# A change to a kernel

A Trainium2 kernel in Tile for eight cores. Each change is traced through the code before it is run; then its result is given, and at the end why.

## The inputs

From the reference program:

~~~python
D_MODEL = 1024
BATCH = 1
SEQ = 256
DEPTH = 2
MOBA_HEADS = 8
MOBA_HEAD_DIM = 64
MOBA_WIDTH = MOBA_HEADS * MOBA_HEAD_DIM
MOBA_BLOCK = 256
MOBA_TOPK = 3
ROPE_THETA = 10000.0
RET_HEADS = 4
RET_QK_DIM = 128
RET_V_DIM = 256
RET_QK_WIDTH = RET_HEADS * RET_QK_DIM
RET_V_WIDTH = RET_HEADS * RET_V_DIM
RET_CHUNK = 256
PEER_N_KEYS = 128
PEER_N_EXPERTS = PEER_N_KEYS * PEER_N_KEYS
PEER_HEADS = 8
PEER_KEY_DIM = 256
PEER_TOPK = 16
PEER_TOKEN_CHUNK = 128
DN_ALPHA = (2.0 * DEPTH) ** 0.25
DN_BETA = (8.0 * DEPTH) ** -0.25
LN_EPS = 1e-5
NEG = -1e30
IN_SIZES = (MOBA_WIDTH, MOBA_WIDTH, MOBA_WIDTH, RET_QK_WIDTH, RET_QK_WIDTH, RET_V_WIDTH, RET_V_WIDTH, D_MODEL, D_MODEL)
IN_WIDTH = sum(IN_SIZES)
SPLIT_POINTS = tuple(int(v) for v in np.cumsum(IN_SIZES)[:-1])
kernel_name = 'hybrid_moba_retnet_peer_deepnorm'
_drawn_inputs = setup_float32
def setup_float32(seed: int = 0) -> dict:
    key = jax.random.key(0)
    ks = jax.random.split(key, 14)
    f32 = jnp.float32
    offsets = np.concatenate([[0], np.cumsum(IN_SIZES)])
    col_scale = np.ones((IN_WIDTH,), np.float32)
    col_scale[offsets[2]:offsets[3]] = DN_BETA
    col_scale[offsets[5]:offsets[6]] = DN_BETA
    x = jax.random.normal(ks[0], (BATCH, SEQ, D_MODEL), f32)
    w_in = jax.random.normal(ks[1], (DEPTH, D_MODEL, IN_WIDTH), f32) * (D_MODEL ** -0.5) * jnp.asarray(col_scale)
    w_moba_out = jax.random.normal(ks[2], (DEPTH, MOBA_WIDTH, D_MODEL), f32) * (MOBA_WIDTH ** -0.5) * DN_BETA
    w_ret_out = jax.random.normal(ks[3], (DEPTH, RET_V_WIDTH, D_MODEL), f32) * (RET_V_WIDTH ** -0.5) * DN_BETA
    w_out = jax.random.normal(ks[4], (DEPTH, D_MODEL, D_MODEL), f32) * (D_MODEL ** -0.5) * DN_BETA
    ln1_g = 1.0 + 0.02 * jax.random.normal(ks[5], (DEPTH, D_MODEL), f32)
    ln1_b = 0.02 * jax.random.normal(ks[6], (DEPTH, D_MODEL), f32)
    peer_w_query = jax.random.normal(ks[7], (DEPTH, D_MODEL, PEER_HEADS * PEER_KEY_DIM), f32) * (D_MODEL ** -0.5)
    peer_sub_keys = jax.random.normal(ks[8], (DEPTH, 2, PEER_N_KEYS, PEER_KEY_DIM // 2), f32) * ((PEER_KEY_DIM // 2) ** -0.5)
    peer_u = jax.random.normal(ks[9], (DEPTH, PEER_N_EXPERTS, D_MODEL), f32) * (D_MODEL ** -0.5)
    peer_v = jax.random.normal(ks[10], (DEPTH, PEER_N_EXPERTS, D_MODEL), f32) * DN_BETA
    ln2_g = 1.0 + 0.02 * jax.random.normal(ks[11], (DEPTH, D_MODEL), f32)
    ln2_b = 0.02 * jax.random.normal(ks[12], (DEPTH, D_MODEL), f32)
    return {'x': x, 'w_in': w_in, 'w_moba_out': w_moba_out, 'w_ret_out': w_ret_out, 'w_out': w_out,
            'ln1_g': ln1_g, 'ln1_b': ln1_b, 'peer_w_query': peer_w_query, 'peer_sub_keys': peer_sub_keys,
            'peer_u': peer_u, 'peer_v': peer_v, 'ln2_g': ln2_g, 'ln2_b': ln2_b}
def setup_float32(seed=0):
    import zlib
    import numpy as np
    out = dict(_drawn_inputs(seed))
    spreads = {}
    factors = {}
    for name, (base, spread) in spreads.items():
        noise = np.random.default_rng([zlib.crc32(name.encode()), seed]).standard_normal(out[name].shape)
        drawn = base * np.exp(spread * noise) if base else spread * noise
        out[name] = __import__('jax').numpy.asarray(drawn.astype(out[name].dtype))
    for name, factor in factors.items():
        out[name] = (out[name] * factor).astype(out[name].dtype)
    return out
def setup_inputs():
    return {k: jnp.asarray(v).astype(jnp.bfloat16) for k, v in setup_float32(0).items()}
~~~

## The kernel

This version passes the check below. Parts that the changes do not touch are left out, as marked.

~~~python
import math
import numpy as np
import ml_dtypes
import concourse.bass as bass
from concourse import mybir
from concourse.kernels.custom_comms import mesh
BF = mybir.dt.bfloat16
F32 = mybir.dt.float32
U16 = mybir.dt.uint16
A = mybir.AluOpType
F = mybir.ActivationFunctionType
X = mybir.AxisListType.X
GROUPS = [list(range(8))]
DEPTH = 2
ALPHA = (2.0 * DEPTH) ** 0.25
# ... lines 16 to 26 left out
def _tables():
# ... lines 28 to 36 left out
    decay = np.where(diff >= 0, np.exp(log_g[:, None, None] * np.maximum(diff, 0.0)), 0.0) * 128 ** -0.5
    mask = np.where(pos[None, :] <= pos[:, None], 0.0, NEG).reshape(2, 128, 256).transpose(1, 0, 2).reshape(128, 512)
    sel = np.zeros((8, 128, 16), np.float32)
    for r in range(8):
        for q in range(16):
            sel[r, r * 16 + q, q] = 1.0
    b = ml_dtypes.bfloat16
    code = [a * 16 + c for a0, a1, n in CANDS for a in range(a0, a1) for c in range(n)]
    ints = np.concatenate([np.arange(128), np.arange(128), np.array(code)]).astype(np.int32)
    small = np.concatenate([np.eye(128), mask, sel.sum(0), np.full((128, 128), 1.0 / 1024.0)], axis=1).astype(b)
    return dict(rope=tab, decay=decay.reshape(4, 2, 128, 256).transpose(0, 2, 1, 3).reshape(4, 128, 512).astype(np.float32),
                sel=sel.astype(b), small=small, ints=np.tile(ints[None], (128, 1)))
def kernel(tc, ins, outs):
    nc = tc.nc
    pid = nc.sync.partition_id()
    pv = nc.vector.partition_id()
    tabs = {k: nc.inline_tensor(v, name="tab_" + k) for k, v in _tables().items()}
    from contextlib import ExitStack
    ET = mybir.EngineType
    with ExitStack() as es:
        cp = es.enter_context(tc.sbuf_pool(name="const", bufs=1))
        wp = es.enter_context(tc.sbuf_pool(name="wts", bufs=1))
        up = es.enter_context(tc.sbuf_pool(name="ustage", bufs=6))
        sp = es.enter_context(tc.sbuf_pool(name="work", bufs=1))
# ... lines 61 to 63 left out
        def mm():
            return pm.tile([128, 512], F32, name="mm")
        def ut():
            return pu.tile([128, 1024], BF, name="ut")
        small = cp.tile([128, 784], BF, name="small")
        ident, mask, selq, onesb = small[:, 0:128], small[:, 128:640], small[:, 640:656], small[:, 656:784]
# ... lines 70 to 79 stand in the diff
                    after(dma, old)
                    break
            recent.append((dma, cost))
            return dma
        xin = [sp.tile([128, 1024], BF, name=f"xin{t}", tag=("P0", "P1")[t]) for t in range(2)]
        for t in range(2):
            nc.sync.dma_start(out=xin[t][:], in_=ins["x"][0].rearrange("(r h i) d -> h r i d", h=2, i=16)[t])
        W = [dict() for _ in range(DEPTH)]
        def load_mixer(l, load):
            w = W[l]
            wi = ins["w_in"][l]
            def cols(c0, n):
                return wi[:, bass.ds(c0, n)].rearrange("(c p) n -> p c n", p=128)
# ... lines 93 to 107 stand in the diff
            load(nc.sync.dma_start(out=g[:, :, 0:128], in_=cols(4608 + pid * 128, 128)), 1.4)
            load(nc.sync.dma_start(out=g[:, :, 128:256], in_=cols(5632 + pid * 128, 128)), 1.4)
        def load_outs(l, load):
            w = W[l]
            ro = wp.tile([128, 8, 128], BF, name="wRO")
            w["RO"] = ro
            load(nc.sync.dma_start(out=ro[:], in_=ins["w_ret_out"][l][:, bass.ds(pid * 128, 128)].rearrange("(c p) n -> p c n", p=128)), 1.4)
            mo = wp.tile([128, 8, 128], BF, name="wMO")
            w["MO"] = mo
            for k in range(2):
                load(nc.sync.dma_start(out=mo[k * 64:(k + 1) * 64], in_=ins["w_moba_out"][l][:, bass.ds(pid * 128, 128)].rearrange("(c p) n -> p c n", p=64)))
            wo = wp.tile([128, 1024], BF, name="wO")
            w["O"] = wo
            load(nc.sync.dma_start(out=wo[:], in_=ins["w_out"][l][bass.ds(pid * 128, 128), :]))
        def load_q(l, gate=None):
            w = W[l]
            wq = wp.tile([128, 8, 256], BF, name="wQ")
            w["Q"] = wq
            for k in range(2):
                paced(nc.sync.dma_start(out=wq[:, 4 * k:4 * k + 4], in_=ins["peer_w_query"][l][k * 512:(k + 1) * 512, bass.ds(pid * 256, 256)].rearrange("(c p) n -> p c n", p=128)), gate=gate if k == 0 else None)
            sk = wp.tile([128, 2, 128], BF, name="wK")
            w["K"] = sk
            paced(nc.sync.dma_start(out=sk[:], in_=ins["peer_sub_keys"][l].rearrange("k p d -> p k d")))
        def load_u(l, k0, k1, gate=None):
            us = W[l].setdefault("U", [])
            for k in range(k0, k1):
                u = up.tile([128, 1024], BF, name="wU")
                us.append(u)
                paced(nc.sync.dma_start(out=u[:], in_=ins["peer_u"][l][k * 128:(k + 1) * 128]), gate=gate if k == k0 else None)
        def load_v(l, k0, k1, gate=None):
            if k0 == 0:
                W[l]["V"] = wp.tile([128, 16, 1024], BF, name="wV")
            for k in range(k0, k1):
                paced(nc.sync.dma_start(out=W[l]["V"][:, k], in_=ins["peer_v"][l][k * 128:(k + 1) * 128]), gate=gate if k == k0 else None)
        def free_load(dma, cost=0):
# ... lines 143 to 163 stand in the diff
        nc.gpsimd.iota(iota16[:], [[1, 16], [0, 16]], base=0, channel_multiplier=0, allow_small_or_imprecise_dtypes=True)
        ones = cp.tile([128, 128], F32, name="ones")
        nc.vector.memset(ones[:], 1.0 / 1024.0)
        scrap = cp.tile([128, 2], F32, name="scrap")
        mhalf = cp.tile([128, 2], F32, name="mhalf")
        nc.vector.memset(mhalf[:], -0.5)
        nc.vector.memset(scrap[:, bass.ds(pv % 2, 1)], 0.0)
        def warm(n, rhs):
            ps = mm()
            for _ in range(n):
                nc.tensor.matmul(ps[:, 0:rhs.shape[-1]], ident, rhs, start=True, stop=True)
        xc = sp.tile([128, 8, 256], BF, name="xc", tag="ohi")
        for t in range(2):
            ps = ut()
            for c in range(8):
# ... lines 179 to 185 stand in the diff
            ps = ut()
            for c in range(8):
                nc.tensor.transpose(ps[:, c * 32:(c + 1) * 32], xown[:, c * 128:(c + 1) * 128], ident[:32, :32])
            nc.vector.tensor_copy(xs0[:].rearrange("p h c i -> p c h i"), ps[:, 0:256].rearrange("p (c h i) -> p c h i", c=8, h=2))
            ps = ut()
            nc.tensor.transpose(ps[:, 0:64], lnrow[:], ident[:64, :64])
            nc.vector.tensor_copy(ln[:], ps[:, 0:64])
            gains = ln[:].rearrange("p (n g) -> p n g", n=2)[:, :, 0:16]
            nc.vector.tensor_scalar(out=gains, in0=gains, scalar1=C2, scalar2=None, op0=A.mult)
        def lnpar(which, l):
            o = which * 16 + l * 8
            return ln[:, o:o + 8]
        def transpose_keys(l):
            ps = ut()
            for k in range(2):
                nc.tensor.transpose(ps[:, k * 128:(k + 1) * 128], W[l]["K"][:, k], ident)
            kt = wp.tile([128, 2, 128], BF, name="wKT")
            W[l]["KT"] = kt
            nc.scalar.copy(kt[:].rearrange("p k e -> p (k e)"), ps[:, 0:256])
        todo = []
        def fill(n, engines="a"):
            for k in range(n):
                if not todo:
                    return
                l, i = todo.pop(0)
                if i == 0:
                    W[l]["UT"] = wp.tile([128, 8, 16, 128], BF, name="wUT")
                ps = ut()
                for c in range(8):
                    nc.tensor.transpose(ps[:, c * 128:(c + 1) * 128], W[l]["U"][i][:, c * 128:(c + 1) * 128], ident)
                src = ps[:].rearrange("p (c e) -> p c e", c=8)
                (nc.vector.tensor_copy if engines[k % len(engines)] == "v" else nc.scalar.copy)(W[l]["UT"][:, :, i], src)
# ... lines 218 to 221 left out
        def mixer(l, xt, xall, xs):
# ... lines 223 to 225 left out
            t12s = [sp.tile([128, 2, 384], BF, name=f"t12_{t}", tag=f"P{t}") for t in range(2)]
            th = sp.tile([128, 2, 128], F32, name="th", tag="tky0")
            qkT = sp.tile([128, 2, 256], BF, name="qkT")
            mqk = sp.tile([64, 2, 256], BF, name="mqk")
# ... lines 230 to 268 stand in the diff
                nc.scalar.activation(th[:, t], bps[t][:, 320:448], F.Tanh, scale=0.5)
                nc.vector.scalar_tensor_tensor(out=sg[:, t], in0=th[:, t], scalar=1.0, in1=bps[t][:, 320:448], op0=A.add, op1=A.mult)
            mS, mp, mz, mdg, mpt, mpT = ([None] * 2 for _ in range(6))
            def scores(t):
                mS[t] = S = mm()
                nc.tensor.matmul(S[:, 0:256], mqk[:, 0, t * 128:(t + 1) * 128], mqk[:, 1, :], start=True, stop=False)
                nc.tensor.matmul(S[:, 0:256], ident, mask[:, t * 256:(t + 1) * 256], start=False, stop=True)
            def expo(t):
                n = 256
                nm = sp.tile([128, 1], F32, name=f"nm{t}")
                nc.vector.tensor_reduce(out=nm[:], in_=mS[t][:, 0:n], axis=X, op=A.max, negate=True)
                mp[t] = sp.tile([128, 256], BF, name=f"p{t}")
                mz[t] = sp.tile([128, 1], F32, name=f"z{t}")
                nc.scalar.activation(mp[t][:, 0:n], mS[t][:, 0:n], F.Exp, bias=nm[:], accum_out=mz[t][:])
            def diag(t):
                rz = sp.tile([128, 1], F32, name=f"rz{t}")
                nc.vector.reciprocal(rz[:], mz[t][:])
                mdg[t] = sp.tile([128, 128], BF, name=f"dg{t}")
                nc.vector.tensor_scalar(out=mdg[t][:], in0=ident, scalar1=rz[:], scalar2=None, op0=A.mult)
            def probs(t):
                mpt[t] = pt = mm()
                for k in range(2):
                    nc.tensor.matmul(pt[:, k * 128:(k + 1) * 128], mp[t][:, k * 128:(k + 1) * 128], mdg[t][:], start=True, stop=True)
                mpT[t] = sp.tile([128, 256], BF, name=f"pT{t}")
                nc.scalar.copy(mpT[t][:], pt[:, 0:256])
# ... lines 294 to 297 left out
            def ret_scores():
                sps = mm()
                for m in range(2):
                    nc.tensor.matmul(sps[:, m * 256:(m + 1) * 256], qkT[:, 1, m * 128:(m + 1) * 128], qkT[:, 0, :], start=True, stop=True)
                return sps
            def ret_decay(sps):
                sv = sps[:].rearrange("p (m c) -> p m c", m=2)
                for t in range(2):
                    cs = slice(t * 128, (t + 1) * 128)
                    nc.vector.tensor_tensor(out=sT[:, :, cs], in0=sv[:, :, cs], in1=decay[:, :, cs], op=A.mult)
            mv = sp.tile([128, 2, 2], F32, name="mv")
            yps = [None] * 2
            def ret_y(t):
                yps[t] = yp = mm()
                for m in range(2):
                    nc.tensor.matmul(yp[:, 0:256], sT[:, m, t * 128:(t + 1) * 128], vv[:, m, 0:256], start=(m == 0), stop=(m == 1))
            def ret_stats(t):
                st = sp.tile([128, 6], F32, name=f"st{t}")
                nc.vector.bn_stats(st[:], yps[t][:, 0:256])
                nc.vector.bn_aggr(mv[:, t], st[:])
            rs = sp.tile([128, 2], F32, name="rs")
            def ret_rs():
                ve = sp.tile([128, 2], F32, name="ve")
                nc.vector.tensor_scalar(out=ve[:], in0=mv[:, :, 1], scalar1=EPS, scalar2=None, op0=A.add)
                nc.gpsimd.tensor_tensor(out=rs[:], in0=ve[:], in1=mhalf[:], op=A.pow)
            def ret_norm():
                yr0s = []
                for t in range(2):
                    yr0 = sp.tile([128, 128], F32, name=f"yr0{t}")
                    yr0s.append(yr0)
                    nc.vector.scalar_tensor_tensor(out=yr0[:], in0=yps[t][:, bass.ds((pv % 2) * 128, 128)], scalar=mv[:, t, 0:1], in1=sg[:, t], op0=A.subtract, op1=A.mult)
                psT = ut()
                for t in range(2):
# ... lines 331 to 337 stand in the diff
                    gp[0] = mm()
                last = None
                for c in range(8):
# ... lines 341 to 436 stand in the diff
                for n in range(2):
                    op = mm()
# ... lines 439 to 451 stand in the diff
            def bi_(a):
                return a.unsqueeze(2).to_broadcast([128, H, 8, 16])
            def bc_(a):
                return a.unsqueeze(1).unsqueeze(3).to_broadcast([128, H, 8, 16])
# ... lines 456 to 467 stand in the diff
            e2 = sps[:, 32:32 + n].rearrange("p (h i) -> p h i", h=H)
            nc.tensor.matmul(sps[:, 0:n], ones[:], part[:].rearrange("p h i -> p (h i)"), start=True, stop=True)
            for c in range(8):
                nc.tensor.matmul(sps[:, 32:32 + n], onesb, sq[:, :, c, :], start=(c == 0), stop=(c == 7))
# ... lines 472 to 476 left out
            nc.vector.tensor_tensor(out=y[:], in0=a[:], in1=a[:], op=A.mult)
            nc.vector.scalar_tensor_tensor(out=v[:], in0=e2, scalar=EPS, in1=y[:], op0=A.add, op1=A.subtract)
            nc.vector.tensor_tensor(out=d[:], in0=z, in1=bi_(a[:]), op=A.subtract)
            nc.vector.tensor_scalar(out=y[:].bitcast(I32), in0=v[:].bitcast(I32), scalar1=-0.5, scalar2=float(0x5f3759df), op0=A.mult, op1=A.add)
            nc.vector.tensor_tensor(out=a[:], in0=y[:], in1=y[:], op=A.mult)
            nc.vector.tensor_tensor(out=a[:], in0=a[:], in1=v[:], op=A.mult)
            nc.vector.tensor_tensor(out=d[:], in0=d[:], in1=bc_(lnpar(gi, l)), op=A.mult)
            nc.vector.scalar_tensor_tensor(out=a[:], in0=a[:], scalar=K1, in1=a[:], op0=A.add, op1=A.mult)
            nc.vector.scalar_tensor_tensor(out=y[:], in0=a[:], scalar=K0, in1=y[:], op0=A.add, op1=A.mult)
            nc.vector.tensor_tensor(out=d[:], in0=d[:], in1=bi_(y[:]), op=A.mult)
# ... lines 487 to 494 stand in the diff
            v = sp.tile([128, 2, 16], F32, name=f"tv{p}")
            nc.vector.scalar_tensor_tensor(out=ky[:].bitcast(I32), in0=Ss[p][:, 0:256].bitcast(I32), scalar=-128, in1=ints[:, 0:256], op0=A.bitwise_and, op1=A.bitwise_or)
            yield
# ... lines 498 to 503 left out
            yield
            cd = sp.tile([128, NC], F32, name=f"tcd{p}")
            o = 0
            for a0, a1, n in CANDS:
                m = (a1 - a0) * n
                nc.vector.tensor_tensor(out=cd[:, o:o + m].rearrange("p (a b) -> p a b", b=n), in0=v[:, 0, a0:a1].unsqueeze(2).to_broadcast([128, a1 - a0, n]),
                                        in1=v[:, 1, 0:n].unsqueeze(1).to_broadcast([128, a1 - a0, n]), op=A.add)
                o += m
            nc.vector.scalar_tensor_tensor(out=cd[:].bitcast(I32), in0=cd[:].bitcast(I32), scalar=-256, in1=ints[:, 256:256 + NC], op0=A.bitwise_and, op1=A.bitwise_or)
            yield
# ... lines 514 to 520 left out
            yield
# ... lines 522 to 540 left out
            pay = sp.tile([128, 16, 3], BF, name=f"tpay{p}")
# ... lines 542 to 559 left out
        def peer(l, zt, finish, following=None):
            w = W[l]
            zt, fetch = zt
            x = sp.tile([128, 2, 8, 16], F32, name="xs")
# ... lines 564 to 576 left out
            xa = sp.tile([128, 2, 8, 16], F32, name="xa")
# ... lines 578 to 583 left out
            def query(p, k, src, first):
                for c in range(8):
                    ins_ = nc.tensor.matmul(qps[p][k][:, 0:128], w["Q"][:, c, k * 128:(k + 1) * 128], src[:, :, p, c, :],
                                            start=(first and c == 0), stop=(not first and c == 7))
                return ins_
            def split_hi(p, k):
                nc.scalar.copy(qh[:, k, p], qps[p][k][:, 0:128])
            def split_lo(p, k):
                nc.vector.tensor_tensor(out=ql[:, k, p], in0=qps[p][k][:, 0:128], in1=qh[:, k, p], op=A.subtract)
            def search(p):
                S = mm()
                for k in range(2):
                    for i, src in enumerate((qh, ql)):
                        nc.tensor.matmul(S[:, k * 128:(k + 1) * 128], src[:, k, p], w["KT"][:, k], start=(i == 0), stop=(i == 1))
# ... lines 598 to 604 left out
            def hidden(i):
                if i % 2 == 0:
                    hps[0] = mm()
# ... lines 608 to 611 left out
                if i % 2 == 1:
                    pend.append((i, hp))
            query(0, 0, xh, True)
# ... lines 615 to 621 stand in the diff
                split_lo(0, k)
            query(1, 1, xh, True)
            query(1, 0, xl, False)
# ... lines 625 to 628 left out
            def steps(g, n):
                for _ in range(n):
                    if next(g, 0) == 0:
# ... lines 632 to 636 left out
            steps(tops[0], 2)
            for k in range(2):
                split_lo(1, k)
# ... lines 640 to 646 stand in the diff
                steps(tops[0], 5 if i == 2 else 99)
                hidden(i)
                if i >= 5:
# ... lines 650 to 652 left out
            def spread(p):
                ai = pays[p]
                kp = mm()
                for s in range(3):
                    nc.tensor.matmul(kp[:, s * 16:(s + 1) * 16], ai[:, :, :, s].rearrange("p h k -> p (h k)"), sel[:], start=True, stop=True)
# ... lines 658 to 664 stand in the diff
                yield
                for b in range(4):
                    def bq(s):
                        return ijg[:, s, 4 * b:4 * b + 4].unsqueeze(1).to_broadcast([128, 128, 4])
                    nc.vector.tensor_tensor(out=ohi[:, b], in0=iotaj[:], in1=bq(0), op=A.is_equal)
                    nc.vector.tensor_tensor(out=ohj[:, b], in0=iotaj[:], in1=bq(1), op=A.is_equal)
                    nc.vector.tensor_tensor(out=ohi[:, b], in0=ohi[:, b], in1=bq(2), op=A.mult)
                    wpz = mm()
                    for q in range(4):
                        nc.tensor.matmul(wpz[:, q * 128:(q + 1) * 128], ohj[:, b, :, q], ohi[:, b, :, q], start=True, stop=True)
                    nc.scalar.copy(ws[:, :, 4 * b:4 * b + 4].rearrange("p i q -> p q i"), wpz[:].rearrange("p (q i) -> p q i", q=4))
                    if b == 3:
# ... lines 677 to 679 left out
                        if p == 0 and l + 1 < DEPTH:
                            load_u(l + 1, 0, 6)
                    yield
            spreads = [spread(0), spread(1)]
            next(spreads[0])
            for b in range(4):
                if b < 3:
                    hidden(early + b)
                    if l == 0 and b < 2:
                        fill(1)
                next(spreads[0])
                if b != 2:
                    flush()
            steps(tops[1], 99)
            for i in range(early + 3, 16):
                hidden(i)
            flush()
            gv = G[:].rearrange("p i (r h q) -> p i r h q", r=8, h=2)
            xo = sp.tile([128, 2, 8, 16], F32, name="xo")
            hio = sp.tile([128, 2, 16, 8], BF, name="hio")
# ... lines 700 to 702 left out
            def gated(p):
                P = sp.tile([128, 16, 128], BF, name=f"P{p}")
                Ps.append(P)
                for i4 in range(4):
                    sl = slice(i4 * 4, i4 * 4 + 4)
                    gated_ops.append(nc.vector.tensor_tensor(out=P[:, sl].rearrange("p i (r q) -> p i r q", r=8), in0=gv[:, sl, :, p, :],
                                            in1=wrs[p][:, :, sl, :].rearrange("p r i q -> p i r q"), op=A.mult))
            def reduce_(p):
                rc = rc2[:, p]
                fp = mm()
                for c in range(8):
                    first = nc.tensor.matmul(fp[:, c * 16:c * 16 + 16], rc[:, c * 128:(c + 1) * 128], selq, start=True, stop=True)
                zp = sp.tile([128, 1, 8, 16], F32, name=f"zp{p}")
                nc.vector.tensor_tensor(out=zp[:, 0].rearrange("p c i -> p (c i)"), in0=fp[:, 0:128], in1=xa[:, p].rearrange("p c i -> p (c i)"), op=A.add)
                norm = layernorm(zp[:], 1, 2, 3, l, xo[:, p:p + 1], hio[:, p:p + 1].rearrange("p h i c -> p h c i"), f"b{p}", lambda: finish(p, hio))
                next(norm)
                yield first
                yield from norm
            ob2 = sp.tile([128, 2, 1024], BF, name="ob")
            spots = ((0, 4), (0, 9), (0, 12), (0, 15), (1, 2))
            gated(0)
            if l + 1 < DEPTH:
                gates = [gated_ops[0]]
# ... lines 726 to 732 stand in the diff
                if p == 1:
                    gated(1)
                    if l + 1 < DEPTH:
                        nc.scalar.activation(scrap[:], mhalf[:], F.Exp)
                ob = ob2[:, p]
                for n in range(2):
                    op = mm()
                    for i in range(16):
                        if p == 0 and (n, i) in spots:
                            next(spreads[1])
                        if p == 1 and n == 1 and i == 2:
                            red = reduce_(0)
                            next(red)
                        if p == 1 and n == 1 and i == 7:
                            next(red)
                        nc.tensor.matmul(op[:], Ps[p][:, i], w["V"][:, i, n * 512:(n + 1) * 512], start=(i == 0), stop=(i == 15))
# ... lines 749 to 767 stand in the diff
            if p == 0:
                xgs.append(sp.tile([128, 2, 128, 8], BF, name="xg", tag="ohj"))
            xg = xgs[0][:, p]
            allgather(xg.rearrange("p (r i) c -> p r (i c)", r=8), hio[:, p].rearrange("p i c -> p (i c)"), "R p f -> S p R f", "ac"[p])
        def output(p, hio):
# ... lines 773 to 780 left out
            allgather(fa[:, p], fo, "R p f -> S p R f", "ac"[p])
            nc.sync.dma_start(out=outs[0][0].rearrange("(r h i) d -> h i r d", h=2, i=16)[p], in_=fa[:, p])
        todo.extend((0, i) for i in range(16))
# ... lines 784 to 789 stand in the diff
~~~

## The check

Each version is built for the chip and then run in the instruction-level simulator with its race detector on. The run must end, and the outputs must be finite and agree with the reference within bounds. A version can fail by a data race, a semaphore race, a deadlock, NaN or inf, wrong values, a read of memory that it has not written, or a refusal by the build. The simulator fills memory that was never written with NaN and refuses most reads of bytes that still belong to an earlier tile. Tile gives a tile its slot at its first write; tiles of one tag take their slots in the order in which the code first writes them, while other ready work may be reordered; a deadlock over slots is found when the kernel is built. The race detector takes semaphore waits and drains, with what follows from them, as order. Queue order serves between TensorE's matmuls and transposes, except in the row-tile case below; on another engine it does not order a compute instruction's write after an earlier compute instruction's read, whatever the distance. It also counts as data races, when nothing orders them, two engines on one PSUM bank and 32-partition quadrant, reads included; two matmuls from different row tiles of one tiling mode into one bank and quadrant; and two Pool instructions in which different Q7 cores both read or both write the same 16 partitions, the cores being counted from each operand's start partition. A wait on an engine's compute instruction covers its earlier compute instructions. Most reads of SBUF or PSUM bytes last written under another tensor's name are refused, padding included.

## Change 1, to the kernel above

~~~diff
--- before.py
+++ after.py
@@ -70,10 +70,10 @@
         recent = []
         def after(dma, ins):
             tc.add_manual_dep(dma.ins, ins.ins.name, mybir.DependencyInfo(mybir.DependencyClass.Sync, mybir.DependencyReason.DATA), reason="pace")
-        def paced(dma, cost=0.8, gate=None):
+        def paced(dma, cost=0.8, gate=None, window=2.5):
             if gate is not None:
                 after(dma, gate)
-            left = 2.5 - cost
+            left = window - cost
             for old, c in reversed(recent):
                 left -= c
                 if left < 0:
@@ -93,15 +93,17 @@
             a = wp.tile([128, 8, 384], BF, name="wA")
             w["A"] = a
             load(nc.sync.dma_start(out=a[:, :, 0:128], in_=cols(1536 + (pid // 2) * 128, 128)), 1.4)
+            if l == 0:
+                nc.sync.dma_start(out=rope[:].rearrange("p t c -> p (t c)"), in_=tabs["rope"][:, :])
             load(nc.sync.dma_start(out=a[:, :, 128:256], in_=cols(2048 + (pid // 2) * 128, 128)), 1.4)
             load(nc.sync.dma_start(out=a[:, :, 256:320], in_=cols(pid * 64, 64)))
             load(nc.sync.dma_start(out=a[:, :, 320:384], in_=cols(512 + pid * 64, 64)))
-            if l == 0:
-                nc.sync.dma_start(out=rope[:].rearrange("p t c -> p (t c)"), in_=tabs["rope"][:, :])
             b = wp.tile([128, 8, 448], BF, name="wB")
             w["B"] = b
             load(nc.sync.dma_start(out=b[:, :, 0:256], in_=cols(2560 + (pid // 2) * 256, 256)), 1.5)
             load(nc.sync.dma_start(out=b[:, :, 256:320], in_=cols(1024 + pid * 64, 64)))
+            if l == 0:
+                nc.sync.dma_start(out=decay[:].rearrange("p t c -> p (t c)"), in_=tabs["decay"][bass.ds(pid // 2, 1)].rearrange("o p c -> p (o c)"))
             load(nc.sync.dma_start(out=b[:, :, 320:448], in_=cols(3584 + pid * 128, 128)), 1.4)
             g = wp.tile([128, 8, 256], BF, name="wG")
             w["G"] = g
@@ -143,21 +145,18 @@
             return dma
         nc.scalar.dma_start(out=small[:], in_=tabs["small"][:, :])
         rope = cp.tile([128, 2, 288], F32, name="rope")
+        decay = cp.tile([128, 2, 256], F32, name="decay")
         load_mixer(0, free_load)
+        def ahead(dma, cost=0.8):
+            return paced(dma, cost, window=4.5)
+        load_outs(0, ahead)
         xown = sp.tile([32, 1024], BF, name="xown", tag="wsend")
-        nc.sync.dma_start(out=xown[:], in_=ins["x"][0, bass.ds(pid * 32, 32), :])
-        decay = cp.tile([128, 2, 256], F32, name="decay")
-        nc.sync.dma_start(out=decay[:].rearrange("p t c -> p (t c)"), in_=tabs["decay"][bass.ds(pid // 2, 1)].rearrange("o p c -> p (o c)"))
+        ahead(nc.sync.dma_start(out=xown[:], in_=ins["x"][0, bass.ds(pid * 32, 32), :]), 0.2)
         lnrow = cp.tile([64, 128], BF, name="lnrow")
         for i, n in enumerate(("ln1_g", "ln1_b", "ln2_g", "ln2_b")):
-            nc.scalar.dma_start(out=lnrow[i * 16:(i + 1) * 16], in_=ins[n].rearrange("l (c p) -> (l c) p", p=128))
-        load_outs(0, free_load)
+            ahead(nc.sync.dma_start(out=lnrow[i * 16:(i + 1) * 16], in_=ins[n].rearrange("l (c p) -> (l c) p", p=128)), 0.1)
         sel = cp.tile([128, 16], BF, name="sel")
-        nc.sync.dma_start(out=sel[:], in_=tabs["sel"][bass.ds(pid, 1)].rearrange("o p c -> p (o c)"))
         ints = cp.tile([128, 256 + NC], I32, name="ints")
-        nc.sync.dma_start(out=ints[:], in_=tabs["ints"][:, :])
-        load_q(0)
-        load_u(0, 0, 16)
         iotaj = cp.tile([128, 128, 4], BF, name="iotaj")
         nc.gpsimd.iota(iotaj[:], [[1, 128], [0, 4]], base=0, channel_multiplier=0, allow_small_or_imprecise_dtypes=True)
         iota16 = cp.tile([128, 16, 16], BF, name="iota16")
@@ -179,7 +178,7 @@
                 nc.tensor.transpose(ps[:, c * 128:(c + 1) * 128], xin[t][:, c * 128:(c + 1) * 128], ident)
             dst = xc[:, :, t * 128:(t + 1) * 128]
             src = ps[:].rearrange("p (c r) -> p c r", c=8)
-            (nc.vector.tensor_copy if t == 0 else nc.scalar.copy)(dst, src)
+            nc.vector.tensor_copy(dst, src)
         ln = cp.tile([128, 64], F32, name="ln")
         xs0 = sp.tile([128, 2, 8, 16], F32, name="xo")
         def late_setup():
@@ -230,39 +229,43 @@
             sT = sp.tile([128, 2, 256], BF, name="sT")
             pay = sp.tile([128, 384], BF, name="pay")
             aps, bps = [None] * 2, [None] * 2
-            def proj_a(t):
-                aps[t] = ap = mm()
-                for c in range(8):
-                    first = nc.tensor.matmul(ap[:, 0:384], xt(t, c), w["A"][:, c], start=(c == 0), stop=(c == 7))
-                return first
-            def rope_(t):
-                ap, t12 = aps[t], t12s[t]
-                ar = ap[:, 0:256].rearrange("p (b j s) -> p b j s", b=2, s=2)
-                am = ap[:, 256:384].rearrange("p (h s j) -> p h s j", h=2, s=2)
-                def pairs(i):
-                    return t12[:, i, 0:256].rearrange("p (b j s) -> p b j s", b=2, s=2)
+            def proj_a(t, o=0, n=384, c0=0, c1=8):
+                if o == 0 and c0 == 0:
+                    aps[t] = mm()
+                for c in range(c0, c1):
+                    nc.tensor.matmul(aps[t][:, o:o + n], xt(t, c), w["A"][:, c, o:o + n], start=(c == 0), stop=(c == 7))
+            def rope_halves(t):
+                am = aps[t][:, 256:384].rearrange("p (h s j) -> p h s j", h=2, s=2)
                 def halves(i):
-                    return t12[:, i, 256:384].rearrange("p (h s j) -> p h s j", h=2, s=2)
+                    return t12s[t][:, i, 256:384].rearrange("p (h s j) -> p h s j", h=2, s=2)
                 nc.vector.tensor_tensor(out=halves(0), in0=am, in1=rope[:, t, 192:224].unsqueeze(1).unsqueeze(1).to_broadcast([128, 2, 2, 32]), op=A.mult)
                 nc.vector.tensor_tensor(out=halves(1)[:, :, ::-1], in0=am,
                                         in1=rope[:, t, 224:288].rearrange("p (s j) -> p s j", s=2).unsqueeze(1).to_broadcast([128, 2, 2, 32]), op=A.mult)
-                nc.vector.tensor_tensor(out=pairs(0), in0=ar, in1=rope[:, t, 0:64].unsqueeze(1).unsqueeze(3).to_broadcast([128, 2, 64, 2]), op=A.mult)
+            def rope_pairs(t, b0, b1):
+                n = b1 - b0
+                ar = aps[t][:, b0 * 128:b1 * 128].rearrange("p (b j s) -> p b j s", b=n, s=2)
+                def pairs(i):
+                    return t12s[t][:, i, b0 * 128:b1 * 128].rearrange("p (b j s) -> p b j s", b=n, s=2)
+                nc.vector.tensor_tensor(out=pairs(0), in0=ar, in1=rope[:, t, 0:64].unsqueeze(1).unsqueeze(3).to_broadcast([128, n, 64, 2]), op=A.mult)
                 nc.vector.tensor_tensor(out=pairs(1)[:, :, :, ::-1], in0=ar,
-                                        in1=rope[:, t, 64:192].rearrange("p (j s) -> p j s", s=2).unsqueeze(1).to_broadcast([128, 2, 64, 2]), op=A.mult)
-            def rope_sum(t):
-                pm_, pr = mm(), mm()
+                                        in1=rope[:, t, 64:192].rearrange("p (j s) -> p j s", s=2).unsqueeze(1).to_broadcast([128, n, 64, 2]), op=A.mult)
+            def sum_moba(t):
+                pm_ = mm()
                 for b in range(2):
                     for i in range(2):
                         nc.tensor.matmul(pm_[0:64, b * 128:(b + 1) * 128], t12s[t][:, i, 256 + b * 64:320 + b * 64], ident, start=(i == 0), stop=(i == 1))
-                nc.scalar.copy(mqk[:, :, t * 128:(t + 1) * 128], pm_[0:64, 0:256].rearrange("p (b e) -> p b e", b=2))
+                nc.scalar.copy(mqk[:, :, t * 128:(t + 1) * 128], pm_[0:64, 0:256].rearrange("p (b r) -> p b r", b=2))
+            def sum_ret(t):
+                pr = mm()
                 for b in range(2):
                     for i in range(2):
                         nc.tensor.matmul(pr[:, b * 128:(b + 1) * 128], t12s[t][:, i, b * 128:(b + 1) * 128], ident, start=(i == 0), stop=(i == 1))
-                nc.vector.tensor_copy(qkT[:, :, t * 128:(t + 1) * 128], pr[:, 0:256].rearrange("p (b e) -> p b e", b=2))
-            def proj_b(t):
-                bps[t] = bp = mm()
-                for c in range(8):
-                    nc.tensor.matmul(bp[:, 0:448], xt(t, c), w["B"][:, c], start=(c == 0), stop=(c == 7))
+                nc.vector.tensor_copy(qkT[:, :, t * 128:(t + 1) * 128], pr[:, 0:256].rearrange("p (b r) -> p b r", b=2))
+            def proj_b(t, o=0, n=448, c0=0, c1=8):
+                if o == 0 and c0 == 0:
+                    bps[t] = mm()
+                for c in range(c0, c1):
+                    nc.tensor.matmul(bps[t][:, o:o + n], xt(t, c), w["B"][:, c, o:o + n], start=(c == 0), stop=(c == 7))
             def values(t):
                 nc.scalar.copy(vv[:, t], bps[t][:, 0:320])
             def silu(t):
@@ -331,7 +334,7 @@
                     yr = sp.tile([128, 128], BF, name=f"yr{t}")
                     nc.vector.tensor_scalar(out=yr[:], in0=yr0s[t][:], scalar1=rs[:, t:t + 1], scalar2=0.5, op0=A.mult, op1=A.mult)
                     nc.tensor.transpose(psT[:, t * 128:(t + 1) * 128], yr[:], ident)
-                nc.vector.tensor_copy(pay[:, 0:256], psT[:, 0:256])
+                return nc.vector.tensor_copy(pay[:, 0:256], psT[:, 0:256])
             gp = [None]
             def gate(b):
                 if b == 0:
@@ -341,96 +344,111 @@
                     last = nc.tensor.matmul(gp[0][:, b * 256:(b + 1) * 256], w["G"][:, c, b * 128:(b + 1) * 128], xall(c), start=(c == 0), stop=(c == 7))
                 return last
             if l == 0:
-                yield
-                proj_a(0)
-                rope_(0)
-                proj_a(1)
-                rope_(1)
-                rope_sum(0)
-                rope_sum(1)
+                for b in range(2):
+                    for t in range(2):
+                        proj_a(t, b * 128, 128)
+                        rope_pairs(t, b, b + 1)
+                for t in range(2):
+                    proj_a(t, 256, 128)
+                    rope_halves(t)
+                for t in range(2):
+                    sum_moba(t)
+                for t in range(2):
+                    sum_ret(t)
                 scores(0)
                 scores(1)
-                sps = ret_scores()
                 expo(0)
                 expo(1)
-                ret_decay(sps)
-                proj_b(0)
-                diag(0)
-                diag(1)
-                values(0)
-                probs(0)
-                proj_b(1)
-                silu(0)
-                values(1)
-                probs(1)
-            else:
-                proj_a(0)
-                proj_b(0)
-                yield
-                rope_(0)
-                rope_sum(0)
-                values(0)
-                silu(0)
-                first = proj_a(1)
-                load_u(l, 6, 9, first)
-                load_q(l)
-                load_u(l, 9, 16)
-                rope_(1)
-                proj_b(1)
-                silu(1)
-                rope_sum(1)
-                values(1)
                 sps = ret_scores()
-                scores(0)
-                scores(1)
-                ret_decay(sps)
-                expo(0)
-                expo(1)
-            ret_y(0)
-            ret_y(1)
-            gate(0)
-            ret_stats(0)
-            ret_stats(1)
-            ret_rs()
-            if l > 0:
+                for t in range(2):
+                    proj_b(t, 0, 320)
+                    values(t)
                 diag(0)
                 diag(1)
                 probs(0)
                 probs(1)
+                ret_decay(sps)
+                ret_y(0)
+                ret_y(1)
+                for t in range(2):
+                    proj_b(t, 320, 128)
+                    silu(t)
+                ret_stats(0)
+                ret_stats(1)
+                ret_rs()
             else:
+                proj_a(0, c1=4)
+                yield
+                proj_a(0, c0=4)
+                proj_b(0)
+                yield
+                rope_halves(0)
+                rope_pairs(0, 0, 2)
+                sum_moba(0)
+                sum_ret(0)
+                values(0)
+                silu(0)
+                proj_a(1)
+                rope_halves(1)
+                rope_pairs(1, 0, 2)
+                proj_b(1, c1=6)
+                sum_moba(1)
+                sum_ret(1)
+                proj_b(1, c0=6)
+                sps = ret_scores()
+                scores(0)
+                scores(1)
+                values(1)
+                ret_decay(sps)
+                expo(0)
+                expo(1)
                 silu(1)
+                ret_y(0)
+                ret_y(1)
+                gate(0)
+                ret_stats(0)
+                ret_stats(1)
+                ret_rs()
+                diag(0)
+                diag(1)
+                probs(0)
+                probs(1)
             attend(0, mm())
             attend(1, mm())
-            ret_norm()
+            sent = ret_norm()
             ag = sp.tile([128, 8, 384], BF, name="agy", tag="G")
             allgather(ag[:], pay[:], "R p f -> S p R f", "a")
+            if l == 0:
+                paced(nc.sync.dma_start(out=sel[:], in_=tabs["sel"][bass.ds(pid, 1)].rearrange("o p c -> p (o c)")), 0.1, sent)
+                load_u(0, 0, 3)
+                load_q(0)
+                paced(nc.sync.dma_start(out=ints[:], in_=tabs["ints"][:, :]), 0.5)
+                load_u(0, 3, 16)
+                load_v(0, 0, 16)
+                gate(0)
             gate(1)
-            if l == 0:
-                late_setup()
-            transpose_keys(l)
             tg = sp.tile([128, 512], F32, name="tg", tag="wsend")
             nc.scalar.activation(tg[:], gp[0][:], F.Tanh, scale=0.5)
-            xa = sp.tile([128, 2, 8, 16], F32, name="xa")
-            nc.vector.tensor_scalar(out=xa[:], in0=xs[:], scalar1=ALPHA, scalar2=None, op0=A.mult)
-            if l == 0:
-                load_v(0, 0, 16)
-                fill(2, "va")
-            else:
-                fill(4, "va")
-            br = mm()
-            for R in range(8):
-                nc.tensor.matmul(br[:, 0:256], w["RO"][:, R], ag[:, R, 0:256], start=(R == 0), stop=(R == 7))
+            if l > 0:
+                fill(3, "va")
             ba = [mm(), mm()]
             for R in range(8):
                 for t in range(2):
                     nc.tensor.matmul(ba[t][:, 0:128], w["MO"][t * 64:(t + 1) * 64, R], ag[t * 64:(t + 1) * 64, R, 256:384], start=(R == 0), stop=(R == 7))
+            br = [mm(), mm()]
+            for t in range(2):
+                for R in range(8):
+                    nc.tensor.matmul(br[t][:, 0:128], w["RO"][:, R], ag[:, R, t * 128:(t + 1) * 128], start=(R == 0), stop=(R == 7))
             g12 = sp.tile([128, 512], F32, name="g12", tag="wrecv0")
             g1, g2 = g12[:, 0:256], g12[:, 256:512]
             mg = sp.tile([128, 2, 8, 16], BF, name="mg")
-            nc.vector.scalar_tensor_tensor(out=g2, in0=tg[:, 256:512], scalar=1.0, in1=br[:, 0:256], op0=A.add, op1=A.mult)
             for t in range(2):
-                nc.vector.scalar_tensor_tensor(out=g1[:, t * 128:(t + 1) * 128], in0=tg[:, t * 128:(t + 1) * 128], scalar=1.0, in1=ba[t][:, 0:128], op0=A.add, op1=A.mult)
-                nc.vector.tensor_tensor(out=mg[:, t].rearrange("p r i -> p (r i)"), in0=g1[:, t * 128:(t + 1) * 128], in1=g2[:, t * 128:(t + 1) * 128], op=A.add)
+                cs = slice(t * 128, (t + 1) * 128)
+                nc.vector.scalar_tensor_tensor(out=g1[:, cs], in0=tg[:, cs], scalar=1.0, in1=ba[t][:, 0:128], op0=A.add, op1=A.mult)
+            for t in range(2):
+                cs = slice(t * 128, (t + 1) * 128)
+                nc.vector.scalar_tensor_tensor(out=g2[:, cs], in0=tg[:, 256 + t * 128:384 + t * 128], scalar=1.0, in1=br[t][:, 0:128], op0=A.add, op1=A.mult)
+                nc.vector.tensor_tensor(out=mg[:, t].rearrange("p r i -> p (r i)"), in0=g1[:, cs], in1=g2[:, cs], op=A.add)
             ms = sp.tile([128, 2, 1024], BF, name="ms", tag="wsend")
             mr = sp.tile([128, 2, 1024], BF, name="mr", tag="wrecv1")
             for p in range(2):
@@ -439,13 +457,19 @@
                     nc.tensor.matmul(op[:], mg[:, p].rearrange("p r i -> p (r i)"), w["O"][:, n * 512:(n + 1) * 512], start=True, stop=True)
                     (nc.scalar.copy if n == 0 else nc.vector.tensor_copy)(ms[:, p, n * 512:(n + 1) * 512], op[:])
                 alltoall(mr[:, p], ms[:, p], "bc"[p], "R (S q) n -> S (R q) n")
-            fill(3, "vaa")
+            if l == 0:
+                late_setup()
+            transpose_keys(l)
+            xa = sp.tile([128, 2, 8, 16], F32, name="xa")
+            nc.vector.tensor_scalar(out=xa[:], in0=xs[:], scalar1=ALPHA, scalar2=None, op0=A.mult)
+            fill(2, "va")
             zt = sp.tile([128, 2, 8, 16], F32, name="zt")
             def fetch(p):
                 mx = mm()
                 for c in range(8):
-                    nc.tensor.matmul(mx[:, c * 16:c * 16 + 16], mr[:, p, c * 128:(c + 1) * 128], selq, start=True, stop=True)
+                    got = nc.tensor.matmul(mx[:, c * 16:c * 16 + 16], mr[:, p, c * 128:(c + 1) * 128], selq, start=True, stop=True)
                 nc.vector.scalar_tensor_tensor(out=zt[:, p].rearrange("p c i -> p (c i)"), in0=mx[:, 0:128], scalar=0.5, in1=xa[:, p].rearrange("p c i -> p (c i)"), op0=A.mult, op1=A.add)
+                return got
             yield zt, fetch
         def layernorm(z, H, gi, bi, l, x, hi, tag, between, fetch=None):
             n = 16 * H
@@ -456,12 +480,13 @@
             sq = sp.tile([128, H, 8, 16], BF, name="lnsq" + tag)
             part = sp.tile([128, H, 16], F32, name="lnpart" + tag)
             for h in range(H):
-                if fetch:
-                    fetch(h)
+                got = fetch(h) if fetch else None
                 nc.scalar.activation(sq[:, h], z[:, h], F.Square)
                 nc.vector.tensor_reduce(out=part[:, h], in_=z[:, h].rearrange("p c i -> p i c"), axis=X, op=A.add)
             if H == 2:
                 nc.scalar.activation(scrap[:], mhalf[:], F.Gelu_apprx_tanh)
+                if l > 0:
+                    load_v(l, 0, 3, got)
             yield
             sps = mm()
             m = sps[:, 0:n].rearrange("p (h i) -> p h i", h=H)
@@ -487,8 +512,7 @@
             nc.vector.tensor_tensor(out=hi, in0=d[:], in1=bc_(lnpar(bi, l)), op=A.add)
             yield
             between()
-            nc.vector.tensor_tensor(out=x, in0=d[:], in1=bc_(lnpar(bi, l)), op=A.add)
-            yield
+            yield nc.vector.tensor_tensor(out=x, in0=d[:], in1=bc_(lnpar(bi, l)), op=A.add)
         def topk(l, p, Ss, pays):
             ky = sp.tile([128, 256], F32, name=f"tky{p}")
             k2 = sp.tile([128, 2, 128], F32, name=f"tk2{p}")
@@ -615,7 +639,7 @@
             query(0, 1, xh, True)
             ins_ = query(1, 0, xh, True)
             if l > 0:
-                load_v(l, 0, 9, ins_)
+                load_v(l, 3, 12, ins_)
             for k in range(2):
                 query(0, k, xl, False)
                 split_hi(0, k)
@@ -640,7 +664,7 @@
             hidden(1)
             Ss[1] = search(1)
             flush()
-            early = 8 if l else 6
+            early = 7 if l else 6
             for i in range(2, early):
                 if l == 0:
                     fill(1)
@@ -658,7 +682,7 @@
                 ijg = sp.tile([128, 3, 16], BF, name=f"ijg{p}")
                 got = nc.vector.tensor_copy(ijg[:].rearrange("p s q -> p (s q)"), kp[:, 0:48])
                 if l > 0 and p == 0:
-                    load_v(l, 9, 16, got)
+                    load_v(l, 12, 16, got)
                 ohj = sp.tile([128, 4, 128, 4], BF, name="ohj")
                 ohi = sp.tile([128, 4, 128, 4], BF, name="ohi")
                 ws = sp.tile([128, 128, 16], BF, name="wsend")
@@ -726,7 +750,6 @@
                 def load(dma, cost=0.8):
                     return paced(dma, cost, gates.pop() if gates else None)
                 load_mixer(l + 1, load)
-                load_outs(l + 1, paced)
                 todo.extend((l + 1, i) for i in range(16))
             red = None
             for p in range(2):
@@ -749,19 +772,26 @@
                     nc.scalar.copy(ob[:, n * 512:n * 512 + 512], op[:])
                 alltoall(rc2[:, p], ob, "bd"[p], "R (S q) n -> S (R q) n")
             next(red)
+            mix = None
             if l + 1 < DEPTH:
-                fill(4)
+                fill(4, "vava")
+                warm(3, small[:, 128:640])
+                mix = following(xo)
             red = reduce_(1)
             next(red)
-            if l + 1 < DEPTH:
-                warm(2, small[:, 128:640])
-            next(red)
-            if l + 1 < DEPTH:
-                warm(4, small[:, 128:640])
-                mix = following(xo)
+            if mix:
                 next(mix)
             next(red)
-            return mix if l + 1 < DEPTH else None
+            if mix:
+                next(mix)
+                fill(1)
+            gate = next(red)
+            if mix:
+                load_u(l + 1, 6, 9, gate)
+                load_outs(l + 1, paced)
+                load_q(l + 1)
+                load_u(l + 1, 9, 16)
+            return mix
         xgs, fos = [], []
         fas = []
         def next_x(p, hio):
@@ -784,6 +814,5 @@
         def later(xo):
             return mixer(1, lambda t, c: xgs[0][:, t, :, c], lambda c: xgs[0][:, :, :, c], xo)
         mix = mixer(0, lambda t, c: xc[:, c, t * 128:(t + 1) * 128], lambda c: xc[:, c, :], xs0)
-        next(mix)
         mix = peer(0, next(mix), next_x, later)
         peer(1, next(mix), output)
~~~

### Trace

1. Hunks in order.
- `paced` gains `window=2.5`.
- `load_mixer`: the rope DMA moves earlier, and the decay DMA comes in between the wB loads.
- Setup: `decay` is allocated before `load_mixer(0, ...)`. `load_outs(0)`, xown and lnrow go through `ahead`. The sel and ints DMAs, `load_q(0)` and `load_u(0, 0, 16)` leave setup.
- xc: both copies on VectorE.
- Mixer: projections and rope split by columns and by c; `ret_norm` returns its copy.
- Mixer body: new order for l=0 and l=1; br becomes two mm banks; `late_setup`, `transpose_keys` and xa move below tg and ms (tag wsend).
- `fetch` and `layernorm` return instructions; `load_v` is split 3/9/4; `early` goes 8 to 7.
- End of `peer`: mixer 1 is entered in two parts; `load_outs`, `load_u` and `load_q` of l+1 move there.

2. Names and first writers. `load_mixer` uses `rope` and `decay` as closures, and both tiles exist before `load_mixer(0, free_load)`. sel and ints are tiles made in setup and written in mixer 0 after its allgather. The printed readers are `sel[:]` in `spread` and `ints[:, 0:256]` and `ints[:, 256:256 + NC]` in `topk`, both run from `peer`, so the writes come first in code order. `gate = next(red)` is local to `peer`, while the function `gate` belongs to `mixer`, so neither shadows the other.

3. Does the window create a cycle in the pacing? Each paced DMA depends at most on an older entry of `recent` and, for a gate, on an instruction already written. `sent` is the `pay` copy and does not depend on sel. Pacing alone always points backwards; the U slots need their own check (step 9).

4. Split accumulation, l=0. `proj_a(0, 0, 128)` runs c=0..7 with start at 0 and stop at 7, and `proj_a(0, 128, 128)` then starts in the same bank. The Trainium skill's PSUM page says a `first_mm` clears the bits of the whole 2 KiB bank and leaves the data. The first group is complete, so its sums stay. `proj_b(t, 0, 320)` and `proj_b(t, 320, 128)` follow the same shape. With o=320 the guard `if o == 0 and c0 == 0` keeps the old `bps[t]`, so no tile is lost.

5. Split accumulation, l=1. `proj_a(0, c1=4)` starts at c=0, and the second call runs c=4..7 with start false over all 384 columns. `proj_b(1, c1=6)` and `c0=6` do likewise. The matmuls in between (`sps = mm()`, `sum_moba`, `sum_ret`) go to other tiles, hence other banks while the group's tile lives. No foreign start falls inside an open group.

6. Could VectorE read a bank while TensorE writes its next columns? `rope_pairs(0, 0, 1)` reads columns 0..127 of `aps[0]` while `proj_a(0, 128, 128)` writes 128..255. The columns are disjoint, but the bank and quadrants are the same, a collision by the PSUM page. Both go through one tile, and Tile serializes any two engines on one bank within a tensor. `values` against the second `proj_b` is covered in the same way.

7. Coverage of t12. `rope_pairs(t, 0, 1)` and `(t, 1, 2)` fill 0:128 and 128:256 for i=0 and 1; `rope_halves` fills 256:384. `sum_moba` reads 256:384, `sum_ret` reads 0:256. Nothing unwritten is read.

8. Tag wsend with one slot: xown, tg, ms, and ws in `spread`. `tg = sp.tile(..., tag="wsend")` is written before `late_setup()`, whose transposes are the printed readers of xown. Does tg wait for a read that waits for tg? The transposes need `xown`, `ident` and a slot from `ut()`. The preceding ut tile in code order is psT, released by the `pay` copy, which does not use tg. ba and br need ag and their weights, not tg. The op matmuls do need mg and so tg, but the late_setup transposes do not depend on op. They are ready work that may be scheduled ahead; xown is then released and tg gets the slot. The first writes of the tag keep the order xown, tg, ms, then ws. The dependency graph has no cycle.

9. U slots, six. Layer 1's printed fills: `fill(4, "vava")`, `fill(1)`, then `fill(3, "va")` and `fill(2, "va")` in mixer 1, making U0..U9 if layer 0 leaves nothing in `todo`. In that case loads 6..8 need fills 0..2, already written. Loads 9..15 need fills 3..9, which need only loads 3..9. `load_v(1, 0, 3, got)` is paced behind U15, which needs fill 9, and no fill waits for V. For l=0, `load_v` also stands behind U15 and so fill 9; the l=0 fills likewise do not read V.

10. Is every UT column filled before `hidden(i)`? For l=0 the printed fills go from 2+3+4+2=11 to 2+4+2=8. For l=1 they go from 4+4+3=11 to 10. Sixteen are needed, so at least five were made in left-out lines in the passing kernel. At i=2..5 the printed count is i+1, exactly enough for `hidden(i)`. From `hidden(6)` the left-out lines decide, and `fill` returns when `todo` is empty, so surplus calls are possible there. This stays unseen and cannot carry a finding.

11. Generators. mixer(0) now yields once, so removing the bare `next(mix)` fits `peer(0, next(mix), ...)`. mixer(1) yields after c<4, after `proj_b(0)`, then `zt, fetch`. `peer` 0 takes the first two and the outer call takes the third. The `next(red)` after the p loop passes `between()` of half 0, so `xgs[0]` exists before the first `next(mix)`, which reads only `xgs[0][:, 0]`. For half 1, the third `next(red)` after the creating one returns the x write as `gate`, by `yield from norm`; `proj_a(1)` follows it.

12. mm slots; the pool size is left out. For l=0, around `ret_y`, bps0, bps1, yp0 and yp1 live together. Later gp, ba0, ba1, br0 and br1 make five, but gp's release needs only tg, which does not need ba or br. In l=1 yp0, yp1, gp, at0 and at1 overlap, and `ret_norm` frees yp without needing the attend banks. No set of live tiles is seen to wait on a later tile beyond these few.

13. br. Two [128,128] sums replace one [128,256]; g2 takes `tg[:, 256:384]` and `tg[:, 384:512]` with br[0] and br[1], the same pairing as before. Each instruction has one PSUM input, as the PSUM page allows for VectorE.

14. load_v ranges: 0..3, 3..12 and 12..16 give 16 blocks. `k0 == 0` makes the tile in `layernorm`, before the other two calls. Layer 0's V readers precede it.

15. Weighing. No printed line produces a race, stale read or wrong sum. The riskiest new access is the late read of xown behind tg in the one wsend slot, closed by the `late_setup` transposes needing only xown, ident and a ut slot. The unseen fills remain a reserve. The forecast is that the version should pass.

Verdict before the run: it passes the check (chance of passing: 70 in 100).

### Result

The version deadlocked.

~~~text
concourse.bass_interp.DeadlockException: Deadlock detected!
Tile tg_481 (needed by I-482, InstActivation from kernel.py::431) is waiting for a slot of tag 'wsend' of pool 'work' (bufs=1); all of that tag's slots are held by xown_147.
Tile wU_427 (needed by I-428, InstDMACopy from kernel.py::138) is waiting for a slot of tag 'wU' (without tag= or offset=, a tile's tag is its name) of pool 'ustage' (bufs=6); all of that tag's slots are held by wU_409, wU_411, wU_413, wU_421, wU_423, wU_425.
If the tiles on a line above must be live at the same time, raise bufs= for their tag or give some of them another tag.
Core 0, ins I-430, InstDMACopy from kernel.py::138 deadlocked waiting for instruction I-428, InstDMACopy from kernel.py::138 to start in instruction I-430
Core 0, ins I-432, InstDMACopy from kernel.py::138 deadlocked waiting for instruction I-430, InstDMACopy from kernel.py::138 to start in instruction I-432
Core 0, ins I-440, InstDMACopy from kernel.py::138 deadlocked waiting for instruction I-438, InstDMACopy from concourse/kernel
~~~

## Trying a fix

The tg line says that I-482, the Tanh activation that first writes `tg`, waits for the only wsend slot, held by xown_147. xown's last reads are the transposes in `late_setup`. The change moved that call from before `tg` to after both `alltoall` calls, behind the chain tg, g1/g2, mg, op, ms. Step 8 counted on those transposes being scheduled ahead; the run shows they were not. What kept them back is not printed. The wU line follows: wU_427 is U6, written by I-428, with U0 to U5 holding six slots. Layer 0's first fill now stands behind `late_setup`. I-430 and I-432 are paced loads behind I-428. A repair must put xown's reads before `tg` in code. Moving `late_setup` alone does so and keeps the later keys, fills and loads.

~~~diff
--- before.py
+++ after.py
@@ -428,4 +428,6 @@
                 gate(0)
             gate(1)
+            if l == 0:
+                late_setup()
             tg = sp.tile([128, 512], F32, name="tg", tag="wsend")
             nc.scalar.activation(tg[:], gp[0][:], F.Tanh, scale=0.5)
@@ -458,6 +460,4 @@
                     (nc.scalar.copy if n == 0 else nc.vector.tensor_copy)(ms[:, p, n * 512:(n + 1) * 512], op[:])
                 alltoall(mr[:, p], ms[:, p], "bc"[p], "R (S q) n -> S (R q) n")
-            if l == 0:
-                late_setup()
             transpose_keys(l)
             xa = sp.tile([128, 2, 8, 16], F32, name="xa")
~~~

xown is now read for the last time before `tg` asks for wsend, as in the passing kernel, so I-482 gets its slot without any reordering. The fills after the two `alltoall` calls can then free U0 and let U6 load. The ut order stays psT, late_setup, keys, fills. The remaining risk is that U6 to U15 and sixteen V loads still stand before the first fill in code, and a second slot wait could be hidden there. Chance of passing: 77 in 100.

The patched version read memory that it had not written, or went out of bounds.

~~~text
concourse.bass_interp.WorkerFailure: Worker process crashed during simulation: 1 (exit code 1), 2 (exit code 1), 3 (exit code 1), 4 (exit code 1), 5 (exit code 1), 6 (exit code 1), 7 (exit code 1), 8 (exit code 1)
Worker 1 raised RuntimeError: Attempt to read data for sbuf tensor wUT_576 (id: 86) accessed memory that's uninitialized
(The other workers' errors are in this exception's `raised`, and on stderr.)
~~~

### A second try, on top of the first

The first try cured its fault: both slot lines are gone, and the build is past the deadlock. Another fault now shows. `wUT_576` is, by its number just above the tg region, likely layer 0's UT tile; some `hidden(i)` reads a column that no fill wrote. Printed layer 0 fills before the change: 2+3 in the mixer, 4 in the `early` loop and 2 in the `b` loop, 11. After it: 2+4+2, 8, since `fill(2, "va")` alone stands for the five. Step 10 counted this drop but hoped for surplus left-out calls; the run shows that they do not cover it. Layer 1 has the same slip: 4+4+3 became 4+1+3+2, one fewer, and `early` is smaller. Five fills at the shared mixer place restore layer 0's 5+4+2 and give layer 1 thirteen.

~~~diff
--- before.py
+++ after.py
@@ -463,5 +463,5 @@
             xa = sp.tile([128, 2, 8, 16], F32, name="xa")
             nc.vector.tensor_scalar(out=xa[:], in0=xs[:], scalar1=ALPHA, scalar2=None, op0=A.mult)
-            fill(2, "va")
+            fill(5, "va")
             zt = sp.tile([128, 2, 8, 16], F32, name="zt")
             def fetch(p):
~~~

Layer 0 again enters `peer` with five columns filled, as in the passing kernel, and its later fills are unchanged. Layer 1 enters with 13 instead of 11; `fill` returns on an empty `todo`, so a surplus is harmless. No slot cycle arises: U12 needs fill 6 and U15 needs fill 9, all written before `layernorm` asks for V. The left-out fills and the new orders in mixer 1 remain the risk. Chance of passing: 82 in 100.

The patched version passed the check.

The run confirms both mends together, without a run on a chip: for the check, the patch cures the slot deadlock and the unfilled `UT` columns. The first try was stricter than the message in saying that a repair must put the reads of `xown` before `tg` in code: the message also allows more `bufs` or another tag. Its word "now" was wrong too, since layer 0's first fill already stood behind `late_setup` in the passing kernel. The second patch changed the fill count of both layers at once. That layer 1's three extra fills were needed is a guess at left-out lines, and so is layer 0 as the owner of `wUT_576`. Given up are the late place of `late_setup()` and the shift of fills out of mixer 0.

## Why change 1 failed

The deciding rule comes from the code and the message: with one slot, the earlier tile's last reader must be able to run before the later tile's first writer. In the passing kernel `late_setup()` stood before the first write of `tg`, so no reordering was needed. The message does not say what held the transposes back in the failing version, and the body of `alltoall` is not printed.

The second fault has its own rule. Each column of `UT` must be written by a fill that stands before the `hidden(i)` that reads it, because a read takes what the code wrote before it. In the passing kernel the mixer's two calls supplied five columns before `peer` began, and the later fills, printed and left out, supplied the rest in time. The change reduced the mixer's share in layer 0 and left the later lines as they were. The deadlock hid this, since it stopped the version before any column was read.

On a chip. The build stops while the instructions are being ordered, so no program exists and nothing reaches a chip.

The trace in hindsight. Step 8 went wrong. It found the exact slot conflict and closed it with "They are ready work that may be scheduled ahead". That reordering is not guaranteed. The printed order was enough for the warning: `xown` written, `tg` first written, `xown` last read, with `bufs=1`.

Step 9 inherited the error: its rule that the later U loads need only earlier fills is right, but it took for granted that those fills would run, and in layer 0 the first fill stands behind the stalled `late_setup`.

Step 10 counted the fall in printed fills correctly and was wrong to set it aside. The change does not touch the left-out lines, so the totals fell by three and by one with nothing to replace them. The first try's run then read an unfilled part of `UT`, so no surplus call made up for the missing ones in time. The patched version puts the five mixer fills of layer 0 back and gives layer 1 more than it had. Step 15 named the access to `xown` as riskiest, closed it with the same assumption, and left the fills as a reserve.

To carry over. When a change moves the last reader of a one-slot tile below the first write of another tile of its tag, count that as a deadlock risk even if the reader's data is ready; do not rely on the scheduler to lift the reader above it. When a change also lowers the count of the calls that fill a tile, treat the missing ones as a fault unless other calls are seen to replace them before each reader.
